# A change to a kernel

A Trainium2 kernel in raw Bass for eight cores. Each change is traced through the code before it is run; then its result is given, and at the end why.

## The inputs

From the reference program:

~~~python
D_MODEL = 1024
BATCH = 1
SEQ = 1024
DEPTH = 1
CHUNK = 64
N_META = 16
N_HEADS = 8
HEAD_DIM = 64
V_HEAD_DIM = 2 * HEAD_DIM
QK_COLS = N_HEADS * 2 * HEAD_DIM
ATTN_WIDTH = N_HEADS * V_HEAD_DIM
ROPE_DIMS = HEAD_DIM // 4
ROPE_THETA = 500000.0
Q_BLOCK = 128
NEG_INF = -1e30
CONV_WIDTH = D_MODEL
CONV_K = 31
SPLIT_IDX = [QK_COLS, 2 * QK_COLS, 2 * QK_COLS + ATTN_WIDTH,
             2 * QK_COLS + ATTN_WIDTH + 2 * CONV_WIDTH]
IN_COLS = 2 * QK_COLS + ATTN_WIDTH + 2 * CONV_WIDTH + 2 * D_MODEL
PEER_HEADS = 8
PEER_KEYS = 128
PEER_N = PEER_KEYS * PEER_KEYS
PEER_DKEY = 256
PEER_TOPK = 16
PEER_TOKEN_BLOCK = 128
LN_EPS = 1e-5
DEEPNORM_ALPHA = (2 * DEPTH) ** 0.25
DEEPNORM_BETA = (8 * DEPTH) ** -0.25
kernel_name = "hybrid_diffattn_conformer_peer_block"
~~~

The reference program's inputs, by name, type and shape, before any split over the cores:

~~~text
x: float32 [1, 1024, 1024]
meta: float32 [16, 1024]
ln_in_g: float32 [1024]
ln_in_b: float32 [1024]
w_in: float32 [1, 1024, 7168]
b_in: float32 [1, 7168]
lambda_q1: float32 [1, 64]
lambda_k1: float32 [1, 64]
lambda_q2: float32 [1, 64]
lambda_k2: float32 [1, 64]
subln_g: float32 [1, 128]
w_attn_proj: float32 [1, 1024, 1024]
dw_kernel: float32 [1, 31, 1024]
dw_bias: float32 [1, 1024]
conv_ln_g: float32 [1, 1024]
conv_ln_b: float32 [1, 1024]
w_conv_proj: float32 [1, 1024, 1024]
b_conv_proj: float32 [1, 1024]
w_out: float32 [1, 1024, 1024]
b_out: float32 [1, 1024]
ln1_g: float32 [1, 1024]
ln1_b: float32 [1, 1024]
peer_wq: float32 [1, 1024, 2048]
peer_subkeys: float32 [1, 8, 2, 128, 128]
peer_u: float32 [1, 16384, 1024]
peer_v: float32 [1, 16384, 1024]
ln2_g: float32 [1, 1024]
ln2_b: float32 [1, 1024]
~~~

## The kernel

This version passes the check below. Parts that the changes do not touch are left out, as marked.

~~~python
import math
import concourse.bass as bass
from concourse import mybir
F32 = mybir.dt.float32
F32R = mybir.dt.float32r
U32 = mybir.dt.uint32
ACT = mybir.ActivationFunctionType
ALU = mybir.AluOpType
AX = mybir.AxisListType
CORES = 8
P = 128
D = 1024
KD = D // P
T = 1024
M = 16
L = T + M
CHUNK = 64
HEADS = 8
HD = 64
ROT = HD // 8
TAPS = 31
PAD = TAPS - 1
K = 16
KEYS = 128
HALF = 4
TILES = T // P + 1
BANK = 512
LN_EPS = 1e-5
ALPHA = 2.0 ** 0.25
LAM_INIT = 0.8 - 0.6 * math.exp(0.0)
LOWEST = -3.0e38
O_LIMIT = 1.6e18
MASKED = -1e30
OWN = PAD
META = PAD + T
COLS = PAD + L
C_QKV = 0
C_GLU = C_QKV + 12
C_QKV2 = C_GLU + 16
C_FILL = C_QKV2 + 12
FILL_GROUPS = [("gate", 0), ("gate", 1), ("conv", 0), ("gate", 2), ("conv", 1), ("gate", 3)]
C_ATTN = C_FILL + 4 * len(FILL_GROUPS)
C_OUT = C_ATTN + 8
C_QUERY = C_OUT + 8
C_U = C_QUERY + 16
C_V = C_U + 128
CHUNKS = C_V + 128
UGROUPS = 32
SEARCH = 2
PICKS = 33
BATCH = 4
BATCHES = P // BATCH
GATES = [36 + 5 * b // 2 for b in range(BATCHES)]
COEFS = 120
WHOLE = [C_ATTN + x for x in (0, 1, 4, 5)] + [C_OUT + x for x in (4, 5, 6, 7)] + list(range(C_U + SEARCH + 4, C_U + SEARCH + 34))
BATCHES = P // BATCH
RUNS = [0, C_ATTN, C_U, C_V]
SPOTS = [(0, 1, 2, 3, 10, 11, 12, 13, 14, 15), (0, 1, 2, 3, 10, 11, 12, 13, 14, 15, 18, 19, 20, 21),
         (0, 1, 2, 3, 10, 11, 12, 13, 14), (0, 1, 2, 3, 10, 11, 12, 13, 14, 16, 17)]
HIGHS = [(4, 5, 6, 7, 8, 9)] * 2 + [(4, 5, 6, 7, 8)] * 2
LENT = {16: C_V - 1, 17: C_V - 1, 18: C_FILL + 16, 19: C_FILL + 16, 20: C_FILL + 16, 21: C_FILL + 16}
SLOTS = 22
# ... lines 63 to 66 left out
        last, loads = dict(LENT), {}
# ... lines 68 to 81 left out
    def __init__(self, eng, sem):
        self.eng, self.sem, self.n = eng, sem, 0
    def mark(self, ins):
        ins.then_inc(self.sem, 1)
        self.n += 1
        return self.n
    def then(self, ins):
        self.eng.wait_ge(self.sem, self.mark(ins))
def row(ap, n=P):
    return ap.rearrange("(o d) -> o d", o=1).to_broadcast([n, ap.shape[0]])
def tile_cols(t):
    if t == TILES - 1:
        return META, M
    return OWN + t * P, P
def encoder_block(nc, A, out):
    def sem(name):
        return nc.alloc_semaphore(name=name)
    base = 16512
    def place(name, shape, at, dt=F32):
        return nc.alloc_sbuf_tensor_at(name, shape, dt, offset=base + at)
    KB = 1024
    identity = place("identity", [P, P], 0)
    X = 512 + 64 * KB
    TAIL = X + 128 * KB
    HT = COLS * KD * 4
    KT = X + 2 * HT
    VA = KT + HALF * L * 4
    hT = place("hT", [P, 2, KD, COLS], X, F32R)
    hT_hi, hT_lo = hT[:, 0, :, :], hT[:, 1, :, :]
    kT = place("kT", [P, HALF, L], KT)
    v_sb = place("v_sb", [P, TILES, BANK], VA)
    W = VA + TILES * BANK * 4
    h_own = place("h_own", [P, D], W)
    UP = W + 4 * KB
    u_pad = place("u_pad", [P, KD, PAD + P], UP)
    YC = UP + KD * (PAD + P) * 4
    y_conv = place("y_conv", [P, KD, P], YC)
    MK = YC + 4 * KB
    kmask = place("kmask", [P, L], MK, F32R)
    PR = MK + L * 4
    prob = place("prob", [P, 2, L], PR)
    slot_at = [512 + 4 * KB * j for j in range(16)] + [TAIL + 4 * KB, TAIL + 8 * KB, VA, VA + 4 * KB, VA + 14 * KB, PR + 4 * KB]
    raw_slot = [place(f"raw{j}", [P, D], x) for j, x in enumerate(slot_at)]
    part_slot = [place(f"part{j}", [P, D], x, F32R) for j, x in enumerate(slot_at)]
    ring = Ring()
    WT = PR + 2 * L * 4
    wT = place("wT", [P, TILES, P], WT)
    QT = WT + TILES * P * 4
    qT = place("qT", [P, HALF, P], QT)
    o_all = place("o_all", [P, HEADS, P], QT + 2 * KB)
    SM = QT + 6 * KB + 64
    xin = place("xin", [P, 2, D], VA)
# ... lines 134 to 144 left out
    def beside(name, r):
        return place(name, [P, BANK], (X + r * COLS * 4 + 640 + 31) // 32 * 32)
# ... lines 147 to 164 left out
    G = X + 64 * KB
# ... lines 166 to 195 left out
    at = SM
    def small(name, shape, dt=F32):
        nonlocal at
        n = 4
        for x in shape[1:]:
            n *= x
        h = place(name, shape, at, dt)
        at += (n + 31) // 32 * 32
        return h
# ... lines 205 to 210 left out
    qsel = small("qsel", [P, P], F32R)
    qsel_raw = small("qsel_raw", [P, P])
    at = TAIL + 13 * KB + 512
    chan = small("chan", [P, 5, KD])
    lam = small("lam", [P, 6])
# ... lines 216 to 218 left out
    std = small("std", [P, 2, 2])
    negmax = small("negmax", [P, 2])
    sums = small("sums", [P, 2, 2])
    rr = small("rr", [P, 2, 2])
# ... lines 223 to 226 left out
    PS = nc.alloc_psum_tensor("ps", [P, 8, BANK], F32)
    raw_in = [sem(f"raw_in{j}") for j in range(SLOTS)]
    hi_made, lo_made, used = sem("hi_made"), sem("lo_made"), sem("used")
    first_in, rope_in, mask_in, param_in = sem("first_in"), sem("rope_in"), sem("mask_in"), sem("param_in")
    qkb_in, vb_in = sem("qkb_in"), sem("vb_in")
    x_first = [sem("x_first0"), sem("x_first1")]
    x_in = [sem("x_in0"), sem("x_in1")]
    x_used, ln_var, ln_std, ln_xn = sem("x_used"), sem("ln_var"), sem("ln_std"), sem("ln_xn")
    ln_tr, ln_hi, ln_lo = sem("ln_tr"), sem("ln_hi"), sem("ln_lo")
    chain, act_chain, eps_set = sem("chain"), sem("act_chain"), sem("eps_set")
    halved, mask_made, lam_sum, lam_exp = sem("halved"), sem("mask_made"), sem("lam_sum"), sem("lam_exp")
    glu_copied, glu_sum, glu_ev, u_done, u_masked = sem("glu_copied"), sem("glu_sum"), sem("glu_ev"), sem("u_done"), sem("u_masked")
    tap_done, conv_done = sem("tap_done"), sem("conv_done")
    pj, qk_ev, qk_rope, tk, tk_ev, v_ev = (sem(x) for x in ("pj", "qk_ev", "qk_rope", "tk", "tk_ev", "v_ev"))
    at_s, at_mx, at_ex, at_rr, at_mix = (sem("at_" + x) for x in ("s", "mx", "ex", "rr", "mix"))
    at_rest = sem("at_rest")
    at_tr, at_wt, at_o, at_oev = (sem("at_" + x) for x in ("tr", "wt", "o", "oev"))
    y_tr, y_ev, y_var, y_std, y_hat = (sem("y_" + x) for x in ("tr", "ev", "var", "std", "hat"))
    z_tr, z_s, z_hi, z_lo = (sem("z_" + x) for x in ("tr", "s", "hi", "lo"))
    tgb_in, cdb_in, ga_ev, ga_th = (sem(x) for x in ("tgb_in", "cdb_in", "ga_ev", "ga_th"))
    o_small, o_var, o_std, o_norm = (sem("o_" + x) for x in ("small", "var", "std", "norm"))
    o_biased = sem("o_biased")
    o_tr, o_hi, o_lo = (sem("o_" + x) for x in ("tr", "hi", "lo"))
    m_done, m_tr, m_hi, m_lo, m_late = (sem("m_" + x) for x in ("done", "tr", "hi", "lo", "late"))
    o_late = sem("o_late")
    ln1_in, r_var, r_std, h1_done = (sem(x) for x in ("ln1_in", "r_var", "r_std", "h1_done"))
# ... lines 253 to 261 left out
    ATTN_ORDER = (2, 3, 0, 1, 6, 7, 4, 5)
    OUT_ORDER = (0, 1, 4, 5, 2, 3, 6, 7)
    def chunk_source(i):
        if C_ATTN <= i < C_OUT:
            return A["weights"][C_ATTN + ATTN_ORDER[i - C_ATTN]]
        if C_OUT <= i < C_QUERY:
            return A["weights"][C_OUT + OUT_ORDER[i - C_OUT]]
        if i < C_U:
            return A["weights"][i]
        return A["u"][i - C_U] if i < C_V else A["v"][i - C_V]
    def hi(i):
        return part_slot[ring.hi[i]][:, :]
    def lo(i):
        return part_slot[ring.lo[i]][:, :]
    def raw(i):
        return raw_slot[ring.raw[i]][:, :]
    five = PS[:, 0:5, :].rearrange("p b c -> p (b c)")
    S = [five[:, 0:L], five[:, 5 * BANK - L:5 * BANK]]
    REST = L - 2 * BANK
    KEY_RUNS = [[(0, BANK), (BANK, BANK), (2 * BANK, REST)], [(REST, BANK), (REST + BANK, BANK), (0, REST)]]
    W_AT = [(5, j * P) for j in range(4)] + [(6, P + j * P) for j in range(3)] + [(5, 0), (5, P)]
    W_RUNS = [(0, 4), (4, 3), (7, 2)]
    AHEAD = (2, 2)
    FILL = 7
    def fill_bank(g):
        return FILL if g < len(FILL_GROUPS) - 1 else 4
    def half_tiles(bank, f, n=P):
        return PS[:, bank, :].rearrange("p (k c) -> p k c", k=4)[:, :, 0:n]
    LN_ROWS = [P] * 8 + [PAD + M]
    def ln_cols(j):
        if j < TILES - 1:
            return [(0, P, OWN + j * P)]
        return [(0, PAD, 0), (PAD, M, META)]
    def ln_bank(f):
        return 6 + f
    def scaled_by_act(b):
        return b % 3 != 2
    def batch_count(b):
        return len([x for x in range(b + 1) if scaled_by_act(x) == scaled_by_act(b)])
    def fused(x):
        return x % 8 in (3, 6)
    def taps_until(u):
        return 4 * u if u <= TILES else 4 * TILES + 5 * (u - TILES)
    def qkv_first(half):
        return C_QKV2 if half else C_QKV
    def qkv_done(eng, half, u):
        first = qkv_first(half)
        if u == 0:
            eng.wait_ge(used, first + 4)
        elif u == TILES:
            eng.wait_ge(used, first + 8)
        elif u == 2 * TILES:
            eng.wait_ge(used, first + 12)
        else:
            eng.wait_ge(pj, half * 16 + (u if u < TILES else u - 1))
    def unit_tile(u):
        return 0 if u == 0 else (u - 1) % TILES
    with nc.Block() as block:
# ... lines 320 to 364 left out
            def bias_rows(dst, name, halves, count):
                for g, half_row in zip(halves, dst):
                    pool.dma_start(half_row[:, :], row(A[name][g * BANK:g * BANK + BANK])).then_inc(count, 16)
# ... lines 368 to 374 left out
        def _(pe):
            def three(dst, w_hi, w_lo, x_hi, x_lo, first, last):
                nc.tensor.matmul(dst, w_hi, x_hi, start=first, stop=False)
                nc.tensor.matmul(dst, w_hi, x_lo, start=False, stop=False)
                return nc.tensor.matmul(dst, w_lo, x_hi, start=False, stop=last)
            def project(dst, x_hi, x_lo, first_chunk, quarters=range(4), halves=None):
                for q in quarters:
                    c = first_chunk + q
                    if halves is not None and q % 2 == 0:
                        pe.wait_ge(halves, q // 2 + 1)
                    pe.wait_ge(lo_made, ring.made[c])
                    for e in range(2):
                        k = 2 * q + e
                        w = slice(e * BANK, e * BANK + BANK)
                        ins = three(dst, x_hi[:, k, :], x_lo[:, k, :], hi(c)[:, w], lo(c)[:, w], k == 0, k == KD - 1)
                    ins.then_inc(used, 1)
            def whole(dst, xs, c, first, last):
                pe.wait_ge(raw_in[ring.raw[c]], ring.landed[c])
                for e in range(2):
                    ins = nc.tensor.matmul(dst, xs[e], raw(c)[:, e * BANK:e * BANK + BANK], start=first and e == 0,
                                           stop=last and e == 1)
                ins.then_inc(used, 1)
            def turn_half(src, f, banks, done, count):
                pe.wait_ge(done, f + 1)
                for k in range(4):
                    ins = nc.tensor.transpose(PS[:, banks[f], k * P:k * P + P],
                                              src[:, (4 * f + k) * P:(4 * f + k + 1) * P], identity[:, :])
                ins.then_inc(count, 1)
            def turn(src, banks, count):
                for f in range(2):
                    for k in range(4):
                        ins = nc.tensor.transpose(PS[:, banks[f], k * P:k * P + P],
                                                  src[:, (4 * f + k) * P:(4 * f + k + 1) * P], identity[:, :])
                    ins.then_inc(count, 1)
            def turn_ln(j):
                n = LN_ROWS[j]
                src = h_own[:, :] if j == 0 else xn[:, j % 2, :]
                pe.wait_ge(ln_xn, j + 1)
                if j:
                    pe.wait_ge(ln_lo, 2 * j)
                for f in range(2):
                    for k in range(4):
                        ins = nc.tensor.transpose(PS[:, ln_bank(f), k * P:k * P + n],
                                                  src[0:n, (4 * f + k) * P:(4 * f + k + 1) * P], identity[0:n, 0:n])
                    ins.then_inc(ln_tr, 1)
# ... lines 420 to 436 left out
            def branch_piece(x):
                g, q = divmod(x, 4)
                conv = FILL_GROUPS[g][0] == "conv"
                if g == len(FILL_GROUPS) - 1:
                    pe.wait_ge(at_ex, 4 * HALF)
                elif g and q == 0:
                    pe.wait_ge(ga_ev, g)
                if conv and q == 0:
                    pe.wait_ge(z_lo, 2)
                project(PS[:, fill_bank(g), :], zT_hi if conv else own_hi, zT_lo if conv else own_lo, C_FILL + 4 * g,
                        [q])
            def qkv_unit(half, u):
                t = unit_tile(u)
                c0, n = tile_cols(t)
                bank = u % 4
                first = qkv_first(half) + (0 if u == 0 else 4 if u <= TILES else 8)
                one = u in (0, TILES, 2 * TILES)
                if u >= 4 + 10:
                    pe.wait_ge(v_ev, half * TILES + u - 13)
                elif u >= 4:
                    pe.wait_ge(qk_ev, half * 10 + u - 3)
                for q in range(4):
                    c = first + q
                    pe.wait_ge(lo_made, ring.made[c])
                    for e in range(2):
                        k = 2 * q + e
                        w = slice(e * BANK, e * BANK + BANK)
                        ins = three(PS[0:n, bank, :], hT_hi[:, k, c0:c0 + n], hT_lo[:, k, c0:c0 + n],
                                    hi(c)[:, w], lo(c)[:, w], k == 0, k == KD - 1)
                    if one:
                        ins.then_inc(used, 1)
                if not one:
                    ins.then_inc(pj, 1)
            def turn_qk(half, u):
                _, n = tile_cols(unit_tile(u))
                pe.wait_ge(qk_rope, half * 10 + u + 1)
                if u >= 2:
                    pe.wait_ge(tk_ev, half * 10 + u - 1)
                for h in range(HALF):
                    ins = nc.tensor.transpose(PS[:, 4 + u % 2, h * P:h * P + n], k_tok[0:n, u % 2, h * P:h * P + P],
                                              identity[0:n, 0:n])
                ins.then_inc(tk, 1)
            def scores(half, h):
                g = half * HALF + h
                def run(m, i, at, last):
                    r = slice(m * HD, m * HD + HD)
                    c, n = KEY_RUNS[m][i]
                    if at == 0:
                        nc.tensor.matmul(S[m][:, c:c + n], qT[r, h, :], kT[r, h, c:c + n], start=True, stop=False)
                        return
                    ins = nc.tensor.matmul(S[m][:, c:c + n], qsel[r, :], kmask[r, c:c + n], start=False, stop=True)
                    if last is not None:
                        ins.then_inc(last, 1)
                if h:
                    pe.wait_ge(at_ex, 2 * g)
                run(0, 2, 0, None)
                run(0, 2, 1, at_rest)
                for i in range(2):
                    for at in range(2):
                        for m in range(2):
                            run(m, i, at, at_s if m == 0 and i == 1 and at == 1 else None)
                pe.wait_ge(at_rest, g + 1)
                run(1, 2, 0, None)
                run(1, 2, 1, at_s)
            def turn_weights(half, h, runs):
                g = half * HALF + h
                if runs[0] == 0:
                    pe.wait_ge(at_mix, g + 1)
                    pe.wait_ge(at_wt, 3 * g)
                    pe.wait_ge(at_oev, g)
                for b in runs:
                    j0, count = W_RUNS[b]
                    if b == 2:
                        pe.wait_ge(at_wt, 3 * g + 1)
                    for j in range(j0, j0 + count):
                        n = P if j < TILES - 1 else M
                        bank, at = W_AT[j]
                        ins = nc.tensor.transpose(PS[0:n, bank, at:at + P], prob[:, 1, j * P:j * P + n],
                                                  identity[:, :])
                    ins.then_inc(at_tr, 1)
            def sum_values(half, h):
                g = half * HALF + h
                for j in range(TILES):
                    if j == 0:
                        pe.wait_ge(at_wt, 3 * g + 2)
                    elif j == W_RUNS[2][0]:
                        pe.wait_ge(at_wt, 3 * g + 3)
                    n = P if j < TILES - 1 else M
                    ins = nc.tensor.matmul(PS[:, 6, 0:P], wT[0:n, j, :], v_sb[0:n, j, h * P:h * P + P],
                                           start=(j == 0), stop=(j == TILES - 1))
                ins.then_inc(at_o, 1)
            turn_ln(0)
            for half in range(2):
                if half == 0:
                    pe.wait_ge(ln_lo, 2)
                else:
                    pe.wait_ge(at_ex, 2 * HALF)
                    pe.wait_ge(at_wt, 3 * HALF)
                for u in range(2 * TILES + 1):
                    if half == 0 and 1 <= u <= TILES:
                        if u < TILES:
                            turn_ln(u)
                        pe.wait_ge(ln_lo, 2 * u)
                    qkv_unit(half, u)
                    if half == 1 and u == 2 * TILES - 1:
                        pe.wait_ge(conv_done, 2 * (TAPS - 1))
                        pe.wait_ge(at_oev, HALF)
                        pe.wait_ge(glu_copied, 2 * KD)
                        turn(y_conv[:, :, :].rearrange("p k t -> p (k t)"), (6, 7), y_tr)
                    if 1 <= u <= 10:
                        turn_qk(half, u - 1)
                pe.wait_ge(v_ev, (half + 1) * TILES)
                pe.wait_ge(tk_ev, (half + 1) * 10)
                if half == 0:
                    pe.wait_ge(ln_lo, 2 * TILES)
                    pe.wait_ge(mask_made, 2)
                scores(half, 0)
                if half == 1:
                    pe.wait_ge(y_ev, 2)
                    pe.wait_ge(y_hat, 1)
                    turn(y_tok, (5, 6), z_tr)
                fill = branch_piece if half else glu_piece
                ahead = AHEAD[half]
                for x in range(ahead):
                    fill(x)
                for h in range(HALF):
                    if h + 1 < HALF:
                        scores(half, h + 1)
                    if half == 1 and h == 0:
                        pe.wait_ge(z_s, 2)
                    turn_weights(half, h, range(2))
# ... lines 568 to 577 left out
            for f in range(2):
# ... lines 579 to 583 left out
                ins.then_inc(o_tr, 1)
            def early(dst, x_hi, x_lo, first_chunk, first, last):
                for e in range(2):
                    c = first_chunk + e
                    pe.wait_ge(lo_made, ring.made[c])
                    for y in range(2):
                        k, w = 2 * e + y, slice(y * BANK, y * BANK + BANK)
                        ins = three(dst, x_hi[:, k, :], x_lo[:, k, :], hi(c)[:, w], lo(c)[:, w], first and k == 0,
                                    last and k == 3)
                    ins.then_inc(used, 1)
            def late(dst, x, first_chunk, first, last):
                for e in range(2):
                    whole(dst, [x[:, 2 * e + y, :] for y in range(2)], first_chunk + e, first and e == 0, last and e == 1)
# ... lines 597 to 613 left out
            def turn_query(g):
                pe.wait_ge(qy_ev, g + 1)
                if g >= 2:
                    pe.wait_ge(qy_tev, g - 1)
                for j in range(4):
                    ins = nc.tensor.transpose(PS[:, 2 + g % 2, j * P:j * P + P], q_tok[:, g % 2, j * P:j * P + P],
                                              identity[:, :])
                ins.then_inc(qy_tr, 1)
            def score_query(g):
                pe.wait_ge(qy_tev, g + 1)
                if g >= 2:
                    pe.wait_ge(qy_sev, g - 1)
                for j in range(4):
                    ins = nc.tensor.matmul(PS[:, 4 + g % 2, j * P:j * P + P], qyT[:, g % 2, j, :],
                                           sub[:, 4 * g + j, :], start=True, stop=True)
                ins.then_inc(qy_s, 1)
# ... lines 630 to 638 left out
            def gate_batch(b):
                pe.wait_ge(hot_act if scaled_by_act(b) else hot_dve, batch_count(b))
                if b >= 2:
                    pe.wait_ge(g_ev, b - 1)
                for x in range(BATCH):
                    ins = nc.tensor.matmul(PS[:, b % 2, x * P:x * P + P], hot2[:, b % 2, x, :], hot1[:, b % 2, x, :],
                                           start=True, stop=True)
                ins.then_inc(g_mm, 1)
            def turn_act(b):
                pe.wait_ge(ge, b + 1)
                if b == 0:
                    pe.wait_ge(p_ev, 1)
                if b >= 2:
                    pe.wait_ge(cf_done, b - 1)
                for j in range(4):
                    ins = nc.tensor.transpose(PS[:, 2 + b % 2, j * P:j * P + P],
                                              act_tab[:, (4 * b + j) * P:(4 * b + j + 1) * P], identity[:, :])
                ins.then_inc(vt, 1)
# ... lines 657 to 680 left out
            def second(i, f):
                b, j = divmod(i, 4)
                c = C_V + i
                pe.wait_ge(lo_made, ring.made[c])
                w = slice(f * BANK, f * BANK + BANK)
                return three(PS[:, 4 + f, :], c_hi[:, b % 2, j, :], c_lo[:, b % 2, j, :], hi(c)[:, w], lo(c)[:, w],
                             i == 0, i == KEYS - 1)
# ... lines 688 to 700 left out
        def _(act):
            made = 0
            def high(upto):
                nonlocal made
                for i in range(made, min(upto, CHUNKS)):
                    if i in WHOLE:
                        continue
                    act.wait_ge(raw_in[ring.raw[i]], ring.landed[i])
                    if ring.parts_before[i] is not None:
                        act.wait_ge(used, ring.parts_before[i] + 1)
                    nc.scalar.activation(hi(i), raw(i), ACT.Copy).then_inc(hi_made, 1)
                made = max(made, min(upto, CHUNKS))
            c = Chain(act, act_chain)
            def ln_moments(j):
                n, u = LN_ROWS[j], j % 2
                act.wait_ge(x_in[u], 16 * (j // 2))
                act.wait_ge(ln_tr, 2 * (j - 1))
                total, shift, square = (ln_sum[0:n, u, x:x + 1] for x in range(3))
                c.then(nc.scalar.activation(xn[0:n, u, :], xin[0:n, u, :], ACT.Identity, accum_out=total))
                nc.scalar.activation(mv[0:n, u, 0:1], total, ACT.Copy, scale=1.0 / D)
                c.then(nc.scalar.activation(shift, total, ACT.Copy, scale=-1.0 / D))
                c.then(nc.scalar.activation(xn[0:n, u, :], xin[0:n, u, :], ACT.Square, bias=shift, accum_out=square))
                nc.scalar.activation(std[0:n, u, 1:2], square, ACT.Sqrt, bias=eps[0:n, :],
                                     scale=1.0 / D).then_inc(ln_std, 1)
            def root(j):
                act.wait_ge(ln_var, j + 1)
                n, u = LN_ROWS[j], j % 2
                nc.scalar.activation(std[0:n, u, 1:2], std[0:n, u, 0:1], ACT.Sqrt).then_inc(ln_std, 1)
            def high_ln(j):
                for f in range(2):
                    act.wait_ge(ln_tr, 2 * j + f + 1)
                    for r0, n, c0 in ln_cols(j):
                        ins = nc.scalar.activation(hT_hi[:, 4 * f:4 * f + 4, c0:c0 + n],
                                                   half_tiles(ln_bank(f), f)[:, :, r0:r0 + n], ACT.Copy)
                    ins.then_inc(ln_hi, 1)
            def high_turned(dst, banks, turned, count, scale=1.0, halves=range(2)):
                for f in halves:
                    act.wait_ge(turned, f + 1)
                    nc.scalar.activation(dst[:, 4 * f:4 * f + 4, :], half_tiles(banks[f], f), ACT.Copy,
                                         scale=scale).then_inc(count, 1)
            def glu_out(j):
                act.wait_ge(glu_sum, 2 * j + 1)
                nc.scalar.activation(glu_t[:, j % 2, :], glu_t[:, j % 2, :], ACT.Tanh,
                                     scale=0.5).then_inc(glu_ev, 1)
            taken = 0
            def tap_products(upto):
                nonlocal taken
                for x in range(taken, min(upto, 2 * TAPS)):
# ... lines 749 to 761 left out
                    ins.then_inc(tap_done, 1)
                taken = max(taken, min(upto, 2 * TAPS))
            root(0)
            high(1)
# ... lines 766 to 771 left out
            def qk_copy(half, u):
                c0, n = tile_cols(unit_tile(u))
                act.wait_ge(tk, half * 10 + u + 1)
                src = half_tiles(4 + u % 2, 0, n)
                if u == 0:
                    nc.scalar.activation(qT[:, :, :], src, ACT.Copy, scale=HD ** -0.5).then_inc(tk_ev, 1)
                else:
                    nc.scalar.activation(kT[:, :, c0 - OWN:c0 - OWN + n], src, ACT.Copy).then_inc(tk_ev, 1)
            def v_copy(half, u):
                t = unit_tile(u)
                _, n = tile_cols(t)
                qkv_done(act, half, u)
                nc.scalar.activation(v_sb[0:n, t, :], PS[0:n, u % 4, :], ACT.Copy).then_inc(v_ev, 1)
            def exp_map(half, h, m):
                g = half * HALF + h
                if m == 0:
                    act.wait_ge(at_mx, 2 * g + 2)
                    act.wait_ge(at_mix, g)
                    if g >= 2:
                        act.wait_ge(at_rr, g - 1)
                else:
                    act.wait_ge(at_tr, 3 * g)
                nc.scalar.activation(prob[:, m, :], S[m], ACT.Exp, bias=negmax[:, m:m + 1],
                                     accum_out=sums[:, g % 2, m:m + 1]).then_inc(at_ex, 1)
            def weights_copy(g, runs):
                for b in runs:
                    j0, count = W_RUNS[b]
                    act.wait_ge(at_tr, 3 * g + b + 1)
                    bank, at = W_AT[j0]
                    full = count if b < 2 else count - 1
                    ins = nc.scalar.activation(wT[:, j0:j0 + full, :].rearrange("p j t -> p (j t)"),
                                               PS[:, bank, at:at + full * P], ACT.Copy)
                    if b == 2:
                        bank, at = W_AT[TILES - 1]
                        ins = nc.scalar.activation(wT[0:M, TILES - 1, :], PS[0:M, bank, at:at + P], ACT.Copy)
                    ins.then_inc(at_wt, 1)
            def gate_out(x):
                kind, g = FILL_GROUPS[x]
                if kind == "gate":
                    act.wait_ge(ga_ev, x + 1)
                    nc.scalar.activation(tg[g][:, :], tg[g][:, :], ACT.Tanh, scale=0.5).then_inc(ga_th, 1)
            def squares(f):
                act.wait_ge(o_biased, f + 1)
                nc.scalar.activation(o_sq[:, 1, :, :], o_all[:, f * HALF:f * HALF + HALF, :], ACT.Square,
                                     scale=2.0 ** -70).then_inc(o_small, 1)
            for half in range(2):
                first = qkv_first(half)
# ... lines 819 to 822 left out
                for u in range(2 * TILES + 1):
                    if half == 0 and 1 <= u < TILES:
                        high_ln(u)
                        if u + 2 < TILES:
# ... lines 827 to 833 left out
                    if 1 <= u <= 10:
                        qk_copy(half, u - 1)
                    if half == 1 and u == 2 * TILES:
                        for f in range(2):
                            act.wait_ge(y_tr, f + 1)
                            nc.scalar.activation(y_tok[:, f * BANK:f * BANK + BANK], PS[:, 6 + f, :],
                                                 ACT.Copy).then_inc(y_ev, 1)
                    if u >= 10:
                        v_copy(half, u)
                    if half:
                        tap_products(taps_until(u))
                    elif u == TILES + 2:
                        act.wait_ge(mask_in, 32)
                        nc.scalar.activation(kmask[:, :], mask_raw[:, :], ACT.Copy).then_inc(mask_made, 1)
                        nc.scalar.activation(qsel[:, :], qsel_raw[:, :], ACT.Copy).then_inc(mask_made, 1)
                if half == 0:
                    act.wait_ge(lam_sum, 1)
                    nc.scalar.activation(lam[:, 0:2], lam[:, 0:2], ACT.Exp).then_inc(lam_exp, 1)
                    act.wait_ge(halved, 1)
                else:
                    act.wait_ge(y_var, 1)
                    nc.scalar.activation(std[:, 0, 1:2], std[:, 0, 0:1], ACT.Sqrt).then_inc(y_std, 1)
                high(fill + 4)
                exp_map(half, 0, 0)
                exp_map(half, 0, 1)
                if half:
                    for f in range(2):
                        act.wait_ge(z_tr, f + 1)
                        for k in range(4 * f, 4 * f + 4):
                            ins = nc.scalar.activation(z[:, k, :], PS[:, 5 + f, (k % 4) * P:(k % 4 + 1) * P], ACT.Silu,
                                                       bias=chan[:, 4, k:k + 1], scale=chan[:, 3, k:k + 1])
                        ins.then_inc(z_s, 1)
                for h in range(HALF):
# ... lines 867 to 880 left out
                    elif h == 0:
                        act.wait_ge(used, C_FILL)
                        for f in range(2):
                            act.wait_ge(z_s, f + 1)
                            nc.scalar.activation(zT_hi[:, 4 * f:4 * f + 4, :], z[:, 4 * f:4 * f + 4, :],
                                                 ACT.Copy).then_inc(z_hi, 1)
                    elif h == 1:
                        squares(0)
                    if half:
                        gate_out(h)
                    act.wait_ge(at_o, g + 1)
                    nc.scalar.activation(o_all[:, g, :], PS[:, 6, 0:P], ACT.Copy, scale=rr[:, g % 2, 0:1]).then_inc(at_oev, 1)
            high(C_FILL + 22)
            squares(1)
# ... lines 895 to 900 left out
            act.wait_ge(o_tr, 2)
            nc.scalar.activation(oT_late[:, :, :], half_tiles(7, 1), ACT.Copy, scale=sub_g[:, 1:2]).then_inc(o_late, 1)
            high(C_ATTN + 4)
            gate_out(len(FILL_GROUPS) - 1)
# ... lines 905 to 907 left out
            act.wait_ge(m_tr, 2)
            nc.scalar.activation(mT_late[:, :, :], half_tiles(3, 1), ACT.Copy, scale=0.5).then_inc(m_late, 1)
            high(C_QUERY + 2)
            act.wait_ge(r_var, 1)
            nc.scalar.activation(std[:, 0, 1:2], std[:, 0, 0:1], ACT.Sqrt).then_inc(r_std, 1)
            high_turned(h1T_hi, (6, 7), h_tr, h_hi)
            def query_copy(g):
                act.wait_ge(used, C_QUERY + 4 * g + 4)
                if g >= 2:
                    act.wait_ge(qy_tr, g - 1)
                nc.scalar.activation(q_tok[:, g % 2, :], PS[:, g % 2, :], ACT.Copy).then_inc(qy_ev, 1)
            def turned_copy(g):
                act.wait_ge(qy_tr, g + 1)
                if g >= 2:
                    act.wait_ge(qy_s, g - 1)
                nc.scalar.activation(qyT[:, g % 2, :, :], half_tiles(2 + g % 2, 0), ACT.Copy).then_inc(qy_tev, 1)
            def score_copy(g):
                act.wait_ge(qy_s, g + 1)
                nc.scalar.activation(s[:, 4 * g:4 * g + 4, :], half_tiles(4 + g % 2, 0), ACT.Copy).then_inc(qy_sev, 1)
            for g in range(4):
                high(C_QUERY + 4 * g + 8)
                if g == 0:
                    act.wait_ge(h_lo, 2)
                    nc.scalar.activation(h1T[:, :, :], PS[:, 6:8, :].rearrange("p f (k t) -> p (f k) t", t=P),
                                         ACT.Copy).then_inc(h_all, 1)
                query_copy(g)
                if g >= 1:
# ... lines 935 to 937 left out
            def scale_hots(b):
                act.wait_ge(hot_bare, batch_count(b))
                for x in range(BATCH):
                    y = BATCH * b + x
                    ins = nc.scalar.activation(hot2[:, b % 2, x, :], hot2[:, b % 2, x, :], ACT.Copy,
                                               scale=picks[:, 2, y:y + 1])
                ins.then_inc(hot_act, 1)
            def gate_copy(b):
                act.wait_ge(g_mm, b + 1)
                t = BATCH * b
                nc.scalar.activation(gate_tab[:, :, t:t + BATCH], PS[:, b % 2, :].rearrange("p (t a) -> p a t", t=BATCH),
                                     ACT.Copy).then_inc(g_ev, 1)
            def high_coef(b):
                act.wait_ge(cf_done, b + 1)
                if b >= 2:
                    act.wait_ge(used, C_V + 4 * (b - 1))
                nc.scalar.activation(c_hi[:, b % 2, :, :], gate_tab[:, 4 * b:4 * b + 4, :], ACT.Copy).then_inc(ch, 1)
            for i in range(C_V - C_U):
                n, q = divmod(i, 4)
# ... lines 957 to 966 left out
                elif i == SEARCH + 24:
                    act.wait_ge(cv_found, 1)
                    nc.scalar.activation(pick[:, 2, :, :], pick[:, 2, :, :], ACT.Exp).then_inc(cv_exp, 1)
                elif i == PICKS:
                    act.wait_ge(p_tr, 1)
                    nc.scalar.activation(picks[:, :, :].rearrange("p j t -> p (j t)"), PS[:, 2, 0:3 * P],
                                         ACT.Copy).then_inc(p_ev, 1)
                elif i in (COEFS + 2, COEFS + 5):
                    high_coef((i - COEFS) // 4)
# ... lines 976 to 986 left out
        def _(dve):
            c = Chain(dve, chain)
            made = 0
            def low(upto):
                nonlocal made
                for i in range(made, min(upto, CHUNKS)):
                    if i in WHOLE:
                        continue
                    dve.wait_ge(hi_made, ring.made[i])
                    nc.vector.tensor_tensor(lo(i), raw(i), hi(i).bitcast(F32),
                                            ALU.subtract).then_inc(lo_made, 1)
                made = max(made, min(upto, CHUNKS))
            def moments(x, n, u, count):
                nc.vector.bn_stats(stats[0:n, 0, :], x[0:n, 0:BANK])
                c.then(nc.vector.bn_stats(stats[0:n, 1, :], x[0:n, BANK:D]))
                variance(n, u, count)
            def variance(n, u, count):
                c.then(nc.vector.bn_aggr(mv[0:n, u, :], stats[0:n, :, :].rearrange("p a b -> p (a b)")))
                nc.vector.tensor_scalar(std[0:n, u, 0:1], mv[0:n, u, 1:2], LN_EPS, None, ALU.add).then_inc(count, 1)
            def norm(j):
                n, u = LN_ROWS[j], j % 2
# ... lines 1008 to 1022 left out
            def low_ln(j):
                for f in range(2):
                    dve.wait_ge(ln_hi, 2 * j + f + 1)
                    for r0, n, c0 in ln_cols(j):
                        ins = nc.vector.tensor_tensor(hT_lo[:, 4 * f:4 * f + 4, c0:c0 + n],
                                                      half_tiles(ln_bank(f), f)[:, :, r0:r0 + n],
                                                      hT_hi[:, 4 * f:4 * f + 4, c0:c0 + n].bitcast(F32), ALU.subtract)
                    ins.then_inc(ln_lo, 1)
            def low_turned(dst, high_part, banks, high_made, count, scale, halves=range(2)):
                for f in halves:
                    k = slice(4 * f, 4 * f + 4)
                    dve.wait_ge(high_made, f + 1)
                    nc.vector.scalar_tensor_tensor(dst[:, k, :], half_tiles(banks[f], f), scale,
                                                   high_part[:, k, :].bitcast(F32), ALU.mult,
                                                   ALU.subtract).then_inc(count, 1)
# ... lines 1038 to 1050 left out
            def glu_mix(j):
                dve.wait_ge(glu_ev, j + 1)
                dve.wait_ge(glu_sum, 2 * j + 2)
                nc.vector.scalar_tensor_tensor(u_pad[:, j, :], glu_t[:, j % 2, :], 1.0, glu_a[:, j % 2, :], ALU.add,
                                               ALU.mult).then_inc(u_done, 1)
# ... lines 1056 to 1080 left out
            def qk_out(half, u):
# ... lines 1082 to 1085 left out
                if u >= 2:
                    dve.wait_ge(tk, done - 1)
                bias = qk_bias[0:n, (0 if u == 0 else BANK):(BANK if u == 0 else D)]
                x = k_tok[0:n, u % 2, :]
                nc.vector.tensor_tensor(x, PS[0:n, u % 4, :], bias, ALU.add).then_inc(qk_ev, 1)
                dve.wait_ge(qk_ev, done + 1)
                dve.wait_ge(qk_rope, done)
                xm = x.rearrange("p (x d) -> p x d", d=HD)
                r1, r2 = xm[:, :, 0:ROT], xm[:, :, ROT:2 * ROT]
                cs, sn = (y[0:n, t, :].unsqueeze(1).to_broadcast([n, 8, ROT]) for y in (cos_t, sin_t))
                for j, (a, b) in enumerate(((r1, cs), (r2, sn), (r2, cs), (r1, sn))):
                    ins = nc.vector.tensor_tensor(rot[0:n, j, :, :], a, b, ALU.mult)
                c.then(ins)
                nc.vector.tensor_tensor(r1, rot[0:n, 0, :, :], rot[0:n, 1, :, :], ALU.subtract)
                nc.vector.tensor_tensor(r2, rot[0:n, 2, :, :], rot[0:n, 3, :, :], ALU.add).then_inc(qk_rope, 1)
            def maxima(half, h):
                g = half * HALF + h
                dve.wait_ge(at_s, 2 * g + 2)
                for m in range(2):
                    nc.vector.tensor_reduce(negmax[:, m:m + 1], S[m], AX.X, ALU.max, negate=True).then_inc(at_mx, 1)
            def mix(half, h):
                g = half * HALF + h
                dve.wait_ge(at_ex, 2 * g + 2)
                if g >= 2:
                    dve.wait_ge(at_oev, g - 1)
                c.then(nc.vector.reciprocal(rr[:, g % 2, :], sums[:, g % 2, :]))
                nc.vector.scalar_tensor_tensor(rr[:, g % 2, 1:2], rr[:, g % 2, 1:2], sums[:, g % 2, 0:1], lam[:, 5:6],
                                               ALU.mult, ALU.mult).then_inc(at_rr, 1)
                dve.wait_ge(at_rr, g + 1)
                nc.vector.scalar_tensor_tensor(prob[:, 1, :], prob[:, 1, :], rr[:, g % 2, 1:2], prob[:, 0, :],
                                               ALU.mult, ALU.add).then_inc(at_mix, 1)
            def branch_add(x):
                kind, g = FILL_GROUPS[x]
                dst = tg[g] if kind == "gate" else cd[g]
                dve.wait_ge(tgb_in, 64)
                dve.wait_ge(cdb_in, 32)
                dve.wait_ge(used, C_FILL + 4 * x + 4)
                nc.vector.tensor_tensor(dst[:, :], PS[:, fill_bank(x), :], dst[:, :], ALU.add).then_inc(ga_ev, 1)
# ... lines 1124 to 1136 left out
            for half in range(2):
# ... lines 1138 to 1171 left out
                if half == 0:
                    dve.wait_ge(param_in, 9 * 16)
                    c.then(nc.vector.tensor_tensor(lamp[:, :, :], lamv[:, 0:4:2, :], lamv[:, 1:4:2, :], ALU.mult))
                    nc.vector.tensor_reduce(lam[:, 0:2], lamp[:, :, :], AX.X, ALU.add).then_inc(lam_sum, 1)
                    nc.vector.tensor_scalar(taps[:, :, :], taps[:, :, :], 0.5, None, ALU.mult).then_inc(halved, 1)
                    nc.vector.tensor_scalar(sub_g[:, 1:2], sub_g[:, 0:1], 1.0 - LAM_INIT, None, ALU.mult)
                    dve.wait_ge(lam_exp, 1)
# ... lines 1179 to 1286 left out
            def best_eight(vals, src, rows):
                for x in rows:
                    ins = nc.vector.max(vals[:, x, 0:8], src[:, x, :])
                c.then(ins)
            def index_and_drop(vals, idx, src, left, rows):
                for x in rows:
                    nc.vector.max_index(idx[:, x, 0:8], vals[:, x, 0:8], src[:, x, :])
                    ins = nc.vector.match_replace(left[:, x, :], vals[:, x, 0:8], src[:, x, :], LOWEST)
                c.then(ins)
            def next_eight(vals, left, rows):
                for x in rows:
                    ins = nc.vector.max(vals[:, x, 8:16], left[:, x, :])
                c.then(ins)
            def index_next(vals, idx, left, rows):
                for x in rows:
                    ins = nc.vector.max_index(idx[:, x, 8:16], vals[:, x, 8:16], left[:, x, :])
                c.then(ins)
# ... lines 1304 to 1357 left out
                def ones(j):
                    return (iota[:, :].unsqueeze(1).to_broadcast([P, BATCH, KEYS]),
                            picks[:, j, t].unsqueeze(2).to_broadcast([P, BATCH, KEYS]), ALU.is_equal)
# ... lines 1361 to 1369 left out
            def coef(b):
                dve.wait_ge(vt, b + 1)
                g4 = gate_tab[:, 4 * b:4 * b + 4, :]
                nc.vector.tensor_tensor(g4, half_tiles(2 + b % 2, 0), g4, ALU.mult).then_inc(cf_done, 1)
            def low_coef(b):
                dve.wait_ge(ch, b + 1)
                nc.vector.tensor_tensor(c_lo[:, b % 2, :, :], gate_tab[:, 4 * b:4 * b + 4, :],
                                        c_hi[:, b % 2, :, :].bitcast(F32), ALU.subtract).then_inc(cl, 1)
# ... lines 1378 to 1422 left out
    def f(name):
        a = np.asarray(inputs[name])
        return a if name in ("x", "meta", "ln_in_g", "ln_in_b") else a[0]
    def moving(w):
        n = w.shape[1] // BANK
        return w.reshape(4, 2, P, n, BANK).transpose(3, 0, 2, 1, 4).reshape(n * 4, P, 2 * BANK)
    def stationary(w):
        n = w.shape[1] // P
        return w.reshape(KD, P, n, P).transpose(2, 1, 0, 3).reshape(n, P, KD * P)
    def col(v):
        return v.reshape(-1, P).T
# ... lines 1434 to 1437 left out
    for half in range(2):
# ... lines 1439 to 1445 left out
    qsel = np.zeros((P, P), np.float32)
# ... lines 1447 to 1472 left out
    for core in range(CORES):
        order = [core] + [x for x in range(CORES) if x != core]
        flat = frames.reshape(T, D)
        before = flat[core * P - PAD:core * P] if core else np.concatenate([meta[:PAD - M], meta])
        where = np.concatenate([M + x * P + np.arange(P) for x in order]
                               + [np.arange(M), np.zeros(P - M, np.int64)])
        kmask = np.zeros((P, L), np.float32)
# ... lines 1480 to 1483 left out
        def rope(fn):
            return np.ascontiguousarray(fn(angles).astype(np.float32)[where].reshape(TILES, P, ROT).transpose(1, 0, 2))
# ... lines 1486 to 1491 left out
def kernel(**inputs):
# ... lines 1493 to 1497 left out
    args = {name: nc.dram_tensor(f"in_{name}", a.shape, mybir.dt.from_np(a.dtype), kind="ExternalInput").ap()
            for name, a in cores[0].items()}
    out = nc.dram_tensor("out", (P, D), F32, kind="ExternalOutput").ap()
# ... lines 1501 to 1505 left out
~~~

## The check

Each version is built for the chip and then run in the instruction-level simulator with its race detector on. The run must end, and the outputs must be finite and agree with the reference within bounds. A version can fail by a data race, a semaphore race, a deadlock, NaN or inf, wrong values, a read of memory that it has not written, or a refusal by the build. The simulator fills memory that was never written with NaN and refuses most reads of bytes that still belong to an earlier tile.

## Change 1, to the kernel above

~~~diff
--- before.py
+++ after.py
@@ -118,6 +118,7 @@
     y_conv = place("y_conv", [P, KD, P], YC)
     MK = YC + 4 * KB
     kmask = place("kmask", [P, L], MK, F32R)
+    mask = place("mask", [P, L], MK)
     PR = MK + L * 4
     prob = place("prob", [P, 2, L], PR)
     slot_at = [512 + 4 * KB * j for j in range(16)] + [TAIL + 4 * KB, TAIL + 8 * KB, VA, VA + 4 * KB, VA + 14 * KB, PR + 4 * KB]
@@ -237,6 +238,7 @@
     halved, mask_made, lam_sum, lam_exp = sem("halved"), sem("mask_made"), sem("lam_sum"), sem("lam_exp")
     glu_copied, glu_sum, glu_ev, u_done, u_masked = sem("glu_copied"), sem("glu_sum"), sem("glu_ev"), sem("u_done"), sem("u_masked")
     tap_done, conv_done = sem("tap_done"), sem("conv_done")
+    mask_mm, mask_out = sem("mask_mm"), sem("mask_out")
     pj, qk_ev, qk_rope, tk, tk_ev, v_ev = (sem(x) for x in ("pj", "qk_ev", "qk_rope", "tk", "tk_ev", "v_ev"))
     at_s, at_mx, at_ex, at_rr, at_mix = (sem("at_" + x) for x in ("s", "mx", "ex", "rr", "mix"))
     at_rest = sem("at_rest")
@@ -478,26 +480,27 @@
                 ins.then_inc(tk, 1)
             def scores(half, h):
                 g = half * HALF + h
-                def run(m, i, at, last):
+                def run(m, i, last):
                     r = slice(m * HD, m * HD + HD)
                     c, n = KEY_RUNS[m][i]
-                    if at == 0:
-                        nc.tensor.matmul(S[m][:, c:c + n], qT[r, h, :], kT[r, h, c:c + n], start=True, stop=False)
-                        return
-                    ins = nc.tensor.matmul(S[m][:, c:c + n], qsel[r, :], kmask[r, c:c + n], start=False, stop=True)
+                    ins = nc.tensor.matmul(S[m][:, c:c + n], qT[r, h, :], kT[r, h, c:c + n], start=True, stop=True)
                     if last is not None:
                         ins.then_inc(last, 1)
                 if h:
                     pe.wait_ge(at_ex, 2 * g)
-                run(0, 2, 0, None)
-                run(0, 2, 1, at_rest)
+                run(0, 2, at_rest)
                 for i in range(2):
-                    for at in range(2):
-                        for m in range(2):
-                            run(m, i, at, at_s if m == 0 and i == 1 and at == 1 else None)
+                    for m in range(2):
+                        run(m, i, at_s if m == 0 and i == 1 else None)
                 pe.wait_ge(at_rest, g + 1)
-                run(1, 2, 0, None)
-                run(1, 2, 1, at_s)
+                run(1, 2, at_s)
+            def spread_mask():
+                pe.wait_ge(mask_made, 2)
+                pe.wait_ge(ln_lo, 2 * TILES)
+                pe.wait_ge(tk_ev, 10)
+                for bank, c, n in ((6, 0, BANK), (7, BANK, BANK), (4, 2 * BANK, REST)):
+                    ins = nc.tensor.matmul(PS[:, bank, 0:n], qsel[0:HD, :], kmask[0:HD, c:c + n], start=True, stop=True)
+                ins.then_inc(mask_mm, 1)
             def turn_weights(half, h, runs):
                 g = half * HALF + h
                 if runs[0] == 0:
@@ -537,6 +540,8 @@
                         if u < TILES:
                             turn_ln(u)
                         pe.wait_ge(ln_lo, 2 * u)
+                    if half == 0 and u == 2 * TILES - 1:
+                        spread_mask()
                     qkv_unit(half, u)
                     if half == 1 and u == 2 * TILES - 1:
                         pe.wait_ge(conv_done, 2 * (TAPS - 1))
@@ -548,8 +553,7 @@
                 pe.wait_ge(v_ev, (half + 1) * TILES)
                 pe.wait_ge(tk_ev, (half + 1) * 10)
                 if half == 0:
-                    pe.wait_ge(ln_lo, 2 * TILES)
-                    pe.wait_ge(mask_made, 2)
+                    pe.wait_ge(mask_out, 1)
                 scores(half, 0)
                 if half == 1:
                     pe.wait_ge(y_ev, 2)
@@ -785,13 +789,14 @@
             def exp_map(half, h, m):
                 g = half * HALF + h
                 if m == 0:
-                    act.wait_ge(at_mx, 2 * g + 2)
+                    act.wait_ge(at_mx, 2 * g + 1)
                     act.wait_ge(at_mix, g)
                     if g >= 2:
                         act.wait_ge(at_rr, g - 1)
                 else:
+                    act.wait_ge(at_mx, 2 * g + 2)
                     act.wait_ge(at_tr, 3 * g)
-                nc.scalar.activation(prob[:, m, :], S[m], ACT.Exp, bias=negmax[:, m:m + 1],
+                nc.scalar.activation(prob[:, m, :], S[m], ACT.Exp, scale=-1.0, bias=negmax[:, m:m + 1],
                                      accum_out=sums[:, g % 2, m:m + 1]).then_inc(at_ex, 1)
             def weights_copy(g, runs):
                 for b in runs:
@@ -846,6 +851,10 @@
                         act.wait_ge(mask_in, 32)
                         nc.scalar.activation(kmask[:, :], mask_raw[:, :], ACT.Copy).then_inc(mask_made, 1)
                         nc.scalar.activation(qsel[:, :], qsel_raw[:, :], ACT.Copy).then_inc(mask_made, 1)
+                    if half == 0 and u == 2 * TILES:
+                        act.wait_ge(mask_mm, 1)
+                        nc.scalar.activation(mask[:, 0:2 * BANK], PS[:, 6:8, :].rearrange("p b c -> p (b c)"), ACT.Copy)
+                        nc.scalar.activation(mask[:, 2 * BANK:L], PS[:, 4, 0:REST], ACT.Copy).then_inc(mask_out, 1)
                 if half == 0:
                     act.wait_ge(lam_sum, 1)
                     nc.scalar.activation(lam[:, 0:2], lam[:, 0:2], ACT.Exp).then_inc(lam_exp, 1)
@@ -1101,8 +1110,10 @@
             def maxima(half, h):
                 g = half * HALF + h
                 dve.wait_ge(at_s, 2 * g + 2)
+                dve.wait_ge(mask_out, 1)
                 for m in range(2):
-                    nc.vector.tensor_reduce(negmax[:, m:m + 1], S[m], AX.X, ALU.max, negate=True).then_inc(at_mx, 1)
+                    nc.vector.tensor_tensor_reduce(S[m], S[m], mask[:, :], -1.0, -LOWEST, ALU.add, ALU.min,
+                                                   negmax[:, m:m + 1]).then_inc(at_mx, 1)
             def mix(half, h):
                 g = half * HALF + h
                 dve.wait_ge(at_ex, 2 * g + 2)
~~~

### Trace

1. The hunks in order.
 - Placement: `mask` [P, L] fp32 is added at offset `MK`, the same bytes as `kmask`.
 - Semaphores: `mask_mm` and `mask_out` are added.
 - `scores`: the accumulating qsel/kmask matmul is removed, and each run becomes one matmul with start and stop both true.
 - `spread_mask`: three new PE matmuls go into banks 6, 7 and 4.
 - PE loop: `spread_mask()` is called before unit 17 of half 0. The waits on `ln_lo` and `mask_made` before `scores(0, 0)` become a wait on `mask_out`.
 - `exp_map`: m = 0 waits for `at_mx` 2g+1 instead of 2g+2, m = 1 gains the 2g+2 wait, and scale becomes -1.
 - ACT loop: at u = 18 of half 0, two copies go from PSUM to `mask`.
 - `maxima`: `tensor_reduce` becomes `tensor_tensor_reduce`, written in place into `S[m]`, with a wait on `mask_out`.

2. Aliased bytes. Does `mask` overwrite `kmask` while it is still needed? `kmask` is written by ACT at u = TILES+2 = 11 and raises `mask_made` together with `qsel`. PE reads `kmask[0:HD, ...]` after `pe.wait_ge(mask_made, 2)`. The third matmul raises `mask_mm`, and matmuls complete in program order, so all three reads are finished at 1. ACT writes `mask` after `act.wait_ge(mask_mm, 1)`. No printed reader of `kmask` remains after that. The two writes cover columns 0..1023 and 1024..1039, which is all of L = 1040. The overlay is ordered.

3. PSUM for `spread_mask`. Banks 6 and 7 were the LN banks (`ln_bank`). `pe.wait_ge(ln_lo, 2 * TILES)` = 18 waits for the DVE reads there, which themselves follow `ln_hi`. Bank 4 was a `turn_qk` bank; `tk_ev` reaches 10 in half 0, and the wait is for 10. The neighbouring unit 17 uses bank 17 % 4 = 1 and unit 18 uses bank 2. Widths are 512, 512 and 16, one bank each. K is 64 for both operands and both are F32R, as in the removed matmul. These banks are free.

4. Can it deadlock? PE reaches `spread_mask` after issuing units 0..16. ACT raises `mask_made` at its u = 11, after `v_copy(0, 11)`, which needs units already issued. At its u = 18 ACT runs `v_copy(0, 18)` first, which needs `used` from unit 18, so PE must pass `spread_mask` beforehand; its waits are met by ACT work at u ≤ 11 and DVE LN work. PE then waits for `mask_out` only after unit 18. `mask_in` is an early DMA. No cycle shows in the printed lines.

5. Does later PE work wait for the mask copies? `scores(0, 0)` writes bank 4 through `S[1]`, and follows `pe.wait_ge(mask_out, 1)`. The increment sits on the second copy; the Trainium skill states that the ScalarE queue is strict FIFO, and the first copy of banks 6 and 7 was issued earlier on that queue. Fill pieces and weight transposes in banks 5 to 7 come later on PE. Unit 18's own bank is 2. Nothing further is open here.

6. Semaphore counts in `scores`. Per head, `at_rest` rises by 1 on `run(0, 2, at_rest)`. `at_s` rises on m = 0, i = 1 and on `run(1, 2, at_s)`, so by 2. `maxima` waits for 2g+2: g = 0 gives 2, g = 3 gives 8, g = 7 gives 16. The counts agree. The zero region also holds: each output column is now written by one start matmul, so clearing bits in bank 2 cannot disturb a partial sum.

7. Arithmetic. With (S + mask) times -1, the in-place value is -(S + mask), and the min starting from -LOWEST = 3e38 is -max. `Exp` with scale -1 and bias negmax gives exp(S + mask - max). A masked entry becomes about 1e30, and its exponent goes far negative, giving 0. Both maps take the mask from partitions 0..63 of qsel and kmask; the host fill of qsel is left out, but the m = 0 map already used those rows for the same queries and keys. The sign is consistent.

8. Legality of `tensor_tensor_reduce`. in0 is PSUM and in1 is SBUF, so there is one PSUM tensor input, as the Trainium skill requires of VectorE. The output is fp32 in PSUM, a 4-byte dtype. The accumulator output is `negmax[:, m:m + 1]`. The old reduction also spanned the same three banks on its read. No refusal follows from these lines.

9. The moved wait in `exp_map`. Which banks do the two maps use? `five` has 2560 columns. `S[0]` is columns 0..1039: banks 0, 1 and columns 0..15 of bank 2. `S[1]` is columns 1520..2559: columns 496..511 of bank 2, then banks 3 and 4. Bank 2 belongs to both, on all 128 partitions.

10. Run g = 0. DVE waits for `at_s` 2 and `mask_out` 1, then issues m = 0; at its completion `at_mx` = 1. DVE goes straight on to m = 1, which reads and writes `S[1]`, bank 2 included. ACT, at `exp_map(0, 0, 0)`, waits for `act.wait_ge(at_mx, 2 * g + 1)` = 1 and `at_mix` 0, both met. It then reads `S[0]`, bank 2 included, while DVE's m = 1 instruction runs. Is there another order between them? `act.wait_ge(at_mx, 2 * g + 2)` now stands only on the m = 1 branch, after this activation is issued, and DVE waits for nothing from ACT between its two instructions. Before the change 2g+2 = 2 held ACT back until both were done.

11. Is sharing only the bank harmful, with disjoint columns? The Trainium skill states that ScalarE and VectorE on one bank and quadrant at once raise a collision even at disjoint columns, and that PSUM should be guarded by bank and quadrant rather than by address. The remaining code follows this: `sum_values` waits for `at_wt` 3g+2 before writing bank 6 columns 0..127, although the copied weights sit at 128 and up, and ACT waits for `h_lo` 2 before rereading banks 6 and 7. Within the instructions DVE meets bank 2 at its first 16 columns and ACT at its last 16, so the exact cycles may differ, but no semaphore imposes that separation.

12. A middle trip, g = 2: `at_mx` reaches 5 after m = 0 and ACT needs 5, plus `at_mix` 2 and `at_rr` 1, which come from earlier heads. The overlap is open again. At g = 7, 15 suffices while m = 1 raises 16; it is the same.

13. The rest of the pipeline. The next head's `scores` waits for `at_ex` 2g, so the in-place S and `negmax` are not overwritten early; `exp_map` m = 1 waits for 2g+2 before reading `S[1]`. These close.

14. Weighing. The overlay, counts, arithmetic and operand rules all hold. The one thing left open is bank 2: ACT's exponential of map 0 against DVE's reduction and write-back of map 1, unordered from the first head on. A bank-level race check should report it first. The remaining doubt is whether a check working on bytes or exact cycles would accept the disjoint columns. The forecast is a PSUM bank conflict.

Verdict before the run: it fails with a data race (chance of passing: 20 in 100).

### Result

The version failed with a data race.

~~~text
PsumBankConflict: PSUM bank conflict (core 0): Activation READ(ps) and the earlier DVE WRITE(ps) both use PSUM bank 2, partitions 0-31, and nothing orders them: the earlier instruction is DVE instruction #151 and engine Activation is only synchronized with DVE instructions through #150.
Prior Instruction I-7772 : DVE TENSOR_TENSOR_REDUCE_ADD_MIN out=[dt.float32@ps_set+1520:[[4096, 128], [1, 1040]], dt.float32@negmax_189_set+1:[[2, 128], [1, 1]]] in=[dt.float32@ps_set+1520:[[4096, 128], [1, 1040]], dt.float32@mask_57_set:[[1040, 128], [1, 1040]], 300000000000000000000000000000000000000, -1] isa_opcode=174 verify=True op_name=TENSOR_TENSOR_REDUCE_ADD_MIN rd1_en=True subdim=0 shape=CustomDveShape.TTSS imm2=0.0 row=1 perf_max=0 stateful=False 
Current Instruction I-5760 : ACT Activation wait:S[at_mix]>=0 out=[dt.float32@prob_58_set:[[2080, 128], [1, 1040]], dt.float32@sums_190_set:[[4, 128], [1, 1]]] in=[dt.float32@ps_set:[[4096, 128], [1, 1040]], dt.float32@negmax_189_set:[[2, 128], [1, 1]], -1, 0] func=ActivationFunctionType.Exp  update:S[at_ex]++1
~~~

## Trying a fix

Step 10 found this: Activation I-5760 reads `ps` for map 0 in bank 2, synchronized only through DVE #150, while DVE #151 (I-7772) writes from `ps` column 1520. The m = 0 branch must again wait for `at_mx` 2g+2, covering every head.

~~~diff
--- before.py
+++ after.py
@@ -790,5 +790,5 @@
                 g = half * HALF + h
                 if m == 0:
-                    act.wait_ge(at_mx, 2 * g + 1)
+                    act.wait_ge(at_mx, 2 * g + 2)
                     act.wait_ge(at_mix, g)
                     if g >= 2:
~~~

Both DVE instructions of a head complete before ACT reads either map, so bank 2 is ordered. DVE waits only for `at_s` and `mask_out` there, so no new cycle arises, and the m = 1 wait becomes redundant. The doubt left is what the first fault hid: the values from the in-place reduction, the qsel rows left out, and later uses of bytes the new `mask` keeps alive. Chance of passing: 82 in 100.

The patched version passed the check.

The patch cures the fault at every head: map 0's exponential is ordered after both reductions, as the pass in the simulator confirms (the patched version was not run on a chip). It gives up the overlap of map 0's exponential with map 1's reduction; the mask held in SBUF and the in-place reduction stay. The m = 1 wait for `2 * g + 2` is now redundant but harmless.

## Why change 1 failed

The rule comes from the Trainium skill's PSUM page: engines are kept apart by bank and quadrant, disjoint columns included. The unchanged kernel met it by waiting for `2 * g + 2` at m = 0, which held ACT until both DVE instructions were complete.

On a chip (not run) a collision needs accesses at the same time. DVE meets bank 2 first in its stream and ACT last in its own, so harm is possible but not settled.

The trace in hindsight. The forecast was right, and by the real cause; steps 9 and 10 decided it, and both hold. The doubt in step 14, whether disjoint columns would be accepted, is settled: the checker refuses by bank and partitions. The patched version keeps the shared bytes of `kmask` and `mask`, `spread_mask` and the in-place reduction, so its pass agrees with what steps 2 to 8 closed. Step 7 rested partly on the left-out fill of `qsel`. No second fault showed behind the first.

To carry over. When a semaphore threshold is lowered so that one engine may start after the first of two instructions of another, list the PSUM banks that the second instruction and the early access use. Check that they share no bank and quadrant, even at disjoint columns, or that something else orders the two.
